# A change to a kernel

A Trainium2 kernel in raw Bass. Each change is traced through the code before it is run; then its result is given, and at the end why.

## The inputs

From the reference program:

~~~python
D_MODEL = 1024
BATCH = 1
SEQ = 256
DEPTH = 2
N_MIXERS = 2
N_RG_LAYERS = (DEPTH + 1) // 2
N_NSA_LAYERS = DEPTH // 2
RMS_EPS = 1e-6
D_FF = 4 * D_MODEL
D_RNN = D_MODEL
RG_BLOCKS = 4
RG_BLOCK_W = D_RNN // RG_BLOCKS
CONV_W = 4
RG_C = 8.0
N_HEADS = 16
HEAD_DIM = D_MODEL // N_HEADS
N_KV_GROUPS = 4
HEADS_PER_GROUP = N_HEADS // N_KV_GROUPS
CMP_LEN = 32
CMP_STRIDE = 16
CMP_RATIO = CMP_LEN // CMP_STRIDE
SLC_LEN = 64
N_SELECT = 16
WINDOW = 512
Q_BLOCK = 128
Q_COLS = N_HEADS * HEAD_DIM
KV_COLS = N_KV_GROUPS * HEAD_DIM
GATE_COLS = 3 * N_HEADS
NSA_IN_COLS = Q_COLS + 6 * KV_COLS + GATE_COLS
ALIBI_MAX = 8.0
NEG_INF = -1e30
FORCE_BONUS = 1e4
CHUNK = 64
N_A = DEPTH // 2
N_B = DEPTH - N_A
ALPHA = (2.0 * DEPTH) ** 0.25
BETA = (8.0 * DEPTH) ** -0.25
A_HEAD_DIM = 64
A_HEADS = D_MODEL // A_HEAD_DIM
LORA_W = 64
LORA_A = 64
LORA_G = 128
GN_EPS = 64e-5
B_HEAD_DIM = 64
B_HEADS = D_MODEL // (2 * B_HEAD_DIM)
SUBLN_EPS = 1e-5
REL_BUCKETS = 32
REL_MAX_DIST = 128
def setup_inputs(seed=0):
    out = dict(first_inputs(seed))
    for name, value in second_inputs(seed + 1).items():
        if name != "x":
            out[name + "_2"] = value
    return out
def setup_inputs(seed=0):
    import zlib
    import numpy as np
    out = dict(_drawn_inputs(seed))
    spreads = {}
    factors = {'norm_mix': 4.052,
     'norm_final': 2.861,
     'rg_b_a': 8.0,
     'rg_b_x': 8.0,
     'nsa_b_gate': 51.377,
     'nsa_pe_k': 60.474,
     'nsa_pe_v': 39.862,
     'a_w1_2': 5.345,
     'a_w2_2': 5.247,
     'a_a0_2': 6.697,
     'a_lnx_g_2': 16.612,
     'a_lnx_b_2': 44.118,
     'b_lam_2': 3.976,
     'b_subln_g_2': 5.523,
     'norm_ffn': 3.864}
    for name, (base, spread) in spreads.items():
        noise = np.random.default_rng([zlib.crc32(name.encode()), seed]).standard_normal(out[name].shape)
        drawn = base * np.exp(spread * noise) if base else spread * noise
        out[name] = __import__('jax').numpy.asarray(drawn.astype(out[name].dtype))
    for name, factor in factors.items():
        out[name] = (out[name] * factor).astype(out[name].dtype)
    return out
~~~

## The kernel

This version passes the check below. Parts that the changes do not touch are left out, as marked.

~~~python
import math
from contextlib import ExitStack
import concourse.bass as bass
import numpy as np
from concourse import mybir
P = 128
D = 1024
T = 256
NC = D // P
FF = 4 * D
TILE = 4096
RING = 3
# ... lines 13 to 20 left out
DH = 64
# ... lines 22 to 34 left out
    + ["nsa_v", "nsa_c", "nsa_q0", "nsa_q1", "nsa_w1", "nsa_k", "nsa_o0", "nsa_o1"] + _mlp_tiles(1)
    + ["rw_k0", "rw_k1", "rw_lora", "rw_r0", "rw_r1", "rw_v0", "rw_v1", "rw_o0", "rw_o1"] + _mlp_tiles(2)
    + ["da_v0", "da_v1", "da_q0", "da_k0", "da_q1", "da_k1", "da_o0", "da_o1"] + _mlp_tiles(3))
# ... lines 38 to 40 left out
SPLIT_AT, HIGH_SLOT, PAIR_BEFORE = {}, {}, {}
# ... lines 42 to 44 left out
        SPLIT_AT[_name] = _n
# ... lines 46 to 67 left out
TURN, BANK, USE = {}, [], []
def _turns(name, n, first=None):
    TURN[name] = len(BANK)
# ... lines 71 to 74 left out
ACC, TR = {}, {}
def _norm_turns(i, order, transposes=True):
# ... lines 77 to 95 left out
TR[0] = {(th, n): 2 * th + n for th in range(2) for n in range(2)}
# ... lines 97 to 156 left out
def build(nc, weights, params, consts, rows, heads, t5, x_in, out):
# ... lines 158 to 164 left out
    with ctx:
# ... lines 166 to 184 left out
        act_split = over("act_split", 4, [P, NC, 2, T])
# ... lines 186 to 201 left out
        nsa_v = work[:, 7, 1024:2048].rearrange("p (k b g d) -> p k b g d", k=2, b=2, g=4)
# ... lines 203 to 207 left out
        c_pT = work[:, 10, 1024:2048].rearrange("p (h c t) -> p h c t", h=2, c=2)
# ... lines 209 to 252 left out
        def sig(name):
            if name not in sems:
                sems[name] = ctx.enter_context(nc.semaphore(name))
            return sems[name]
        ln_eps, gn_eps = nst[:, 18:19], nst[:, 38:39]
        slot_full = [sig(f"slot_full{i}") for i in range(RING)]
        bank_filled = sig("bank_filled")
# ... lines 260 to 262 left out
        weights_high, weights_split = sig("weights_high"), sig("weights_split")
# ... lines 264 to 275 left out
        def bank(q, n=512):
            return psum[:, BANK[q], 0:n]
# ... lines 278 to 283 left out
        def read_out(eng, q):
            eng.wait_ge(bank_taken[BANK[q]], USE[q] + 1)
        def tile_done(eng, name):
            if name[0:2] == "up":
                layer, b = name[2:].split("_")
                eng.wait_ge(bank_filled, TURN[("up", int(layer), int(b))] + (4 if int(b) else 3))
# ... lines 290 to 315 left out
        def _(sp):
# ... lines 317 to 323 left out
            for quarter in range(4):
                f = slice(1024 * quarter, 1024 * quarter + 1024)
                sp.dma_start(ring[:, 0, f], weights[0, :, f]).then_inc(sig(f"first_tile{quarter}"), 16)
# ... lines 327 to 341 left out
        def _(pe):
            mm = nc.tensor.matmul
            def open_bank(q):
                if USE[q]:
                    pe.wait_ge(bank_taken[BANK[q]], USE[q])
            def idle(q, n):
                for _ in range(n):
                    mm(bank(q), view(zeros[:, 0:1], [[0, P]]), view(zeros[:, 0:1], [[0, 512]]), start=True, stop=True)
# ... lines 350 to 353 left out
            def split_tile(name):
                return high[:, HIGH_SLOT[name], :], low[:, TILE_AT[name] % RING, :]
            def quarter_in(name, quarter):
                pe.wait_ge(weights_split, SPLIT_AT[name] + quarter + 1)
            def acts_in(norm, k):
                if k % 4 == 0:
                    for th in range(2):
                        read_out(pe, TR[norm][(th, k // 4)])
            def product(out, w_hi, w_lo, x_hi, x_lo, start, stop):
                mm(out, w_hi, x_hi, start=start, stop=False)
                mm(out, w_hi, x_lo, start=False, stop=False)
                return mm(out, w_lo, x_hi, start=False, stop=stop)
            def norm(i, th, warm=0, halves=(0, 1)):
                for n in halves:
                    q = TR[i][(th, n)]
                    open_bank(q)
                    if n == 0:
                        idle(q, warm)
                    pe.wait_ge(sig("normed"), 4 * i + 2 * th + n + 1)
                    for c in range(4):
                        at = 512 * n + P * c
                        src = x[:, th, at:at + P] if i >= 4 else buf(XN)[:, th * D + at:th * D + at + P]
                        last = nc.tensor.transpose(bank(q)[:, P * c:P * c + P], src, cst("ident"))
                    last.then_inc(bank_filled, 1)
            def project(name, q, src, ready=None, warm=0, beside=None, ms=range(4), second=None):
                turns = [q, second or q + 1]
                w_hi, w_lo = split_tile(name)
                for m in ms:
                    if m % 2 == 0:
                        open_bank(turns[m // 2])
                        if m == 0:
                            idle(q, warm)
                    for k in range(NC):
                        if m == 0 and k % 2 == 0:
                            quarter_in(name, k // 2)
                        if m == 0 and ready:
                            ready(k)
                        at = k * 512 + m * P
                        last = product(bank2(turns[m // 2])[:, m % 2, :], w_hi[:, at:at + P], w_lo[:, at:at + P],
                                       src[:, k, 0, :], src[:, k, 1, :], k == 0, k == NC - 1)
                        if beside:
                            beside(8 * m + k)
                    if m % 2:
                        last.then_inc(bank_filled, 1)
            def project_whole(name, q, src, ready=None, warm=0):
                w = whole_tile(name)
                for m in range(4):
                    if m % 2 == 0:
                        open_bank(q + m // 2)
                        if m == 0:
                            idle(q, warm)
                    for k in range(NC):
                        if m == 0 and ready:
                            ready(k)
# ... lines 408 to 411 left out
            def project_tokens(name, turns, src, ready=None, beside=None):
                w_hi, w_lo = split_tile(name)
                for th, q in enumerate(turns):
                    t = slice(P * th, P * th + P)
                    open_bank(q)
                    for k in range(NC):
                        if th == 0 and k % 2 == 0:
                            quarter_in(name, k // 2)
                        if ready:
                            ready(th, k)
                        f = slice(k * 512, k * 512 + 512)
                        mm(bank(q), src[:, k, 0, t], w_hi[:, f], start=(k == 0), stop=False)
                        mm(bank(q), src[:, k, 0, t], w_lo[:, f], start=False, stop=False)
                        last = mm(bank(q), src[:, k, 1, t], w_hi[:, f], start=False, stop=(k == NC - 1))
                        if beside:
                            beside(th, k)
                    last.then_inc(bank_filled, 1)
            def project_out(name, i, src, ready=None, halves=(0, 1)):
                def front(th, k):
                    if (th, k) == (1, 5):
                        norm(i, 0)
                for n in halves:
                    project_tokens(f"{name}{n}", [ACC[i][(th, n)] for th in range(2)], src,
                                   ready if n == 0 else None, front if n else None)
            def first_half(ready):
                def once(th, k):
                    if th == 0:
                        ready(k)
                return once
            def mlp(layer, warm):
                acc = ACC[2 * layer + 2]
                i = 2 * layer + 1
                first = TURN[("up", layer, 0)]
                def first_transposes(th):
                    q = first + 1 + 2 * th
                    open_bank(q)
                    pe.wait_ge(sig("first_squared"), 2 * layer + th + 1)
                    for m in range(4):
                        last = nc.tensor.transpose(bank(q)[:, P * m:P * m + P], up_sq_tokens[:, th, P * m:P * m + P],
                                                   cst("ident"))
                    last.then_inc(bank_filled, 1)
                def first_ready(th, k):
                    if k % 4 == 0:
                        read_out(pe, TR[i][(th, k // 4)])
                def first_beside(th, k):
                    at = k - 5
                    if th == 0 and at in (0, 1):
                        norm(i, 1, halves=(at,))
                    if (th, k) == (1, 4):
                        first_transposes(0)
                open_bank(first)
                idle(first, warm)
                project_tokens(f"up{layer}_0", [first, first + 2], act_split, first_ready, first_beside)
                for b in range(FBLOCKS):
                    name = f"up{layer}_{b}"
                    if b:
                        w_hi, w_lo = split_tile(name)
                    for m in range(4 if b else 0):
                        q = TURN[("up", layer, b)] + m
                        open_bank(q)
                        for k in range(NC):
                            if m == 0 and k % 2 == 0:
                                quarter_in(name, k // 2)
                            at = k * 512 + m * P
                            last = product(bank(q, T), w_hi[:, at:at + P], w_lo[:, at:at + P],
                                           act_split[:, k, 0, :], act_split[:, k, 1, :], k == 0, k == NC - 1)
                        last.then_inc(bank_filled, 1)
                    name = f"down{layer}_{b}"
                    w_hi, w_lo = split_tile(name)
                    def down(m, th, n, pairs, start, stop):
                        for i, (a, w) in enumerate(pairs):
                            f = slice(m * D + n * 512, m * D + n * 512 + 512)
# ... lines 484 to 487 left out
                    if b == 0:
                        for th in range(2):
                            for n in range(2):
                                open_bank(acc[(th, n)])
                            read_out(pe, first + 1 + 2 * th)
                            for m in range(4):
                                if th == 0:
                                    quarter_in(name, m)
                                for a, w in ((0, w_hi), (0, w_lo), (1, w_hi)):
                                    for n in range(2):
                                        last = down(m, th, n, [(a, w)], m == 0 and a == 0 and w is w_hi, False)
# ... lines 499 to 501 left out
                    elif b < FBLOCKS - 1:
                        for m in range(4):
                            quarter_in(name, m)
                            pe.wait_ge(sig("up_split"), 4 * (FBLOCKS - 1) * layer + 4 * (b - 1) + m + 1)
                            for th in range(2):
                                for a, w in ((0, w_hi), (0, w_lo), (1, w_hi)):
# ... lines 508 to 510 left out
                    else:
                        for th in range(2):
                            for n in range(2):
                                for m in range(4):
                                    if th == 0 and n == 0:
                                        quarter_in(name, m)
                                        pe.wait_ge(sig("up_split"), 4 * (FBLOCKS - 1) * layer + 4 * (b - 1) + m + 1)
                                    last = down(m, th, n, [(0, w_hi), (0, w_lo), (1, w_hi)], False, m == 3)
                                    if (th, n, m) == (1, 1, 1) and layer < 3:
                                        norm(2 * layer + 2, 0)
                                last.then_inc(bank_filled, 1)
            def project_high_first(name, q, ready):
                w_hi, w_lo = split_tile(name)
                def term(m, k, w, a, start=False, stop=False):
                    at = k * 512 + m * P
                    return mm(bank2(q + m // 2)[:, m % 2, :], w[:, at:at + P], act_split[:, k, a, :],
# ... lines 527 to 529 left out
                for k in range(NC):
                    if k % 2 == 0:
                        pe.wait_ge(weights_high, SPLIT_AT[name] + k // 2 + 1)
                    ready(k)
                    for m in range(4):
                        term(m, k, w_hi, 0, start=(k == 0 and m % 2 == 0))
                for ms in ((0, 1), (2, 3)):
                    for k in range(NC):
                        acts_in(0, k)
                        if k % 2 == 0:
                            quarter_in(name, k // 2)
                        for m in ms:
                            term(m, k, w_hi, 1)
                            last = term(m, k, w_lo, 0, stop=(k == NC - 1))
                    last.then_inc(bank_filled, 1)
            def first_high(k):
                if k % 4 == 0:
                    pe.wait_ge(sig("acts_high"), 3 + k // 4)
            pe.wait_ge(sig("zeroed"), 1)
            open_bank(TR[0][(0, 0)])
            idle(TR[0][(0, 0)], 28)
            pe.wait_ge(sig("ident_in"), 16)
            norm(0, 0)
            norm(0, 1)
            idle(TURN["rg_x0"], 2)
# ... lines 555 to 561 left out
            project("rg_x1", TURN["rg_x1"], act_split)
            def gate_blocks(i):
                w_hi, w_lo = split_tile("rg_gates")
                for quarter in range(4):
                    quarter_in("rg_gates", quarter)
                for blk in (2 * i, 2 * i + 1):
                    pe.wait_ge(sig("xc_split"), blk + 1)
                    for g in range(2):
                        q = TURN[("rg_gates", i)] + 2 * (blk % 2) + g
                        open_bank(q)
                        for m in range(2):
                            for k in range(2):
                                at = ((g * 4 + blk) * 2 + k) * 256 + m * P
                                last = product(bank2(q)[:, m, :], w_hi[:, at:at + P], w_lo[:, at:at + P],
# ... lines 576 to 579 left out
            project("rg_y0", TURN[("rg_y", 0)], act_split, ms=(0, 1))
            gate_blocks(1)
            project("rg_y0", TURN[("rg_y", 1)] - 1, act_split, ms=(2, 3))
            project("rg_y1", TURN[("rg_y", 2)], act_split)
            def hy_in(k):
                if k % 2 == 0:
                    pe.wait_ge(sig("hy_split"), k // 2 + 1)
            project_out("rg_o", 1, xc_split, first_half(hy_in))
            pe.wait_ge(sig("consts_in"), 32)
            mlp(0, 2)
            def first_values(i):
                def ready(th, k):
                    if k % 4 == 0:
                        read_out(pe, TR[i][(th, k // 4)])
                return ready
            def second_norm(i):
                def beside(th, k):
                    if (th, k) in ((0, 5), (0, 6)):
                        norm(i, 1, halves=(k - 5,))
                return beside
            project_tokens("nsa_v", [TURN["v"], TURN["v"] + 1], act_split, first_values(2), second_norm(2))
            project("nsa_c", TURN["c_in"], act_split)
            q = TURN["lam"]
            open_bank(q)
            pe.wait_ge(sig("lam_prod"), 1)
            mm(bank(q, 2), cst("mean_d", slice(0, 64)), small[0:64, SM_LAM:SM_LAM + 2],
               start=True, stop=True).then_inc(bank_filled, 1)
            project("nsa_q0", TURN["q"], act_split)
            w_cmp = whole_tile("nsa_w1")
# ... lines 609 to 620 left out
            project("nsa_q1", TURN["q"] + 2, act_split, beside=lambda step: step < 31 and compress(step))
# ... lines 622 to 625 left out
            for k in range(NC):
                f = slice(k * 48, k * 48 + 48)
                last = product(psum[0:48, BANK[q], 0:T], gate_split[:, 0, f], gate_split[:, 1, f],
                               act_split[:, k, 0, :], act_split[:, k, 1, :], k == 0, k == NC - 1)
# ... lines 630 to 649 left out
            def beside_keys(step):
                if step == 0:
# ... lines 652 to 654 left out
                    for th in range(2):
                        last = nc.tensor.transpose(bank(q)[:, th * 48:th * 48 + 48], gate_rows[:, th * P:th * P + P],
                                                   cst("ident", slice(0, 48))[:, 0:48])
# ... lines 658 to 671 left out
            project("nsa_k", TURN[("k", 0)], act_split, beside=beside_keys, second=TURN[("k", 1)])
            def nsa_scores(j):
                for th in range(2):
                    turns = [TURN[("score", j)] + 2 * th + hf for hf in range(2)]
                    for q in turns:
                        open_bank(q)
                    for br in range(2):
                        for hf, q in enumerate(turns):
                            last = mm(bank(q)[:, br * T:br * T + P * (th + 1)],
                                      chunks(NSA_Q)[half(hf), j, th * P:th * P + P],
                                      nsa_k[half(hf), br, j // 4, 0:P * (th + 1)], start=True, stop=True)
                            if br:
                                last.then_inc(bank_filled, 1)
            def compressed_transposes():
                pe.wait_ge(sig("c_probs"), 1)
                for hf in range(2):
                    q = TURN["c_pT"] + hf
                    open_bank(q)
                    for c in range(2):
                        for th in range(2):
                            last = nc.tensor.transpose(
                                bank(q)[:, (c * 2 + th) * P:(c * 2 + th) * P + P],
                                c_p[:, hf, th, 4 * c:4 * c + 4, :].rearrange("p a b -> p (a b)"), cst("ident"))
                    last.then_inc(bank_filled, 1)
            def nsa_transposes(j):
                for hf in range(2):
                    u = 2 * j + hf
                    pe.wait_ge(sig("probs_scaled"), 2 * u + 2)
                    for br in range(2):
                        q = TURN[("pT", j)] + 2 * hf + br
                        open_bank(q)
                        for at, th, kb in ((0, 0, 0), (1, 1, 0), (2, 1, 1)):
                            last = nc.tensor.transpose(bank(q)[:, at * P:at * P + P],
                                                       nsa_s[:, u % 6, th, br, kb * P:kb * P + P], cst("ident"))
                        last.then_inc(bank_filled, 1)
            def nsa_values(j):
# ... lines 708 to 710 left out
                for turn in range(4):
                    read_out(pe, TURN[("pT", j)] + turn)
                o = [psum[half(hf), BANK[q], :] for hf in range(2)]
                for hf in range(2):
                    mm(o[hf][:, 0:T], c_v[32 * i:32 * i + NCMP, hf, c, :], c_pT[32 * i:32 * i + NCMP, hf, c, :],
                       start=True, stop=False)
                for br in range(2):
                    for hf in range(2):
                        mm(o[hf][:, P:T], nsa_v[:, 1, br, 2 * c + hf, :], nsa_pT[:, (2 * j + hf) % 4, br, T:T + P],
                           start=False, stop=False)
                    for hf in range(2):
                        last = mm(o[hf][:, 0:T], nsa_v[:, 0, br, 2 * c + hf, :], nsa_pT[:, (2 * j + hf) % 4, br, 0:T],
# ... lines 723 to 728 left out
            for j in range(11):
# ... lines 730 to 735 left out
                if j == 3:
                    for i in range(2):
                        read_out(pe, TURN["c_pT"] + i)
# ... lines 739 to 742 left out
            project_out("nsa_o", 3, act_split, first_half(heads_in))
            mlp(1, 2)
            def lora_up(q, w, at, n, out_rows, src, ready):
                pe.wait_ge(sig("mixed"), 4 * ready - 4)
# ... lines 747 to 761 left out
            def head_sums(q0, src, ready=None, counts=None):
                for i in range(4):
                    q = q0 + i
                    if ready:
                        pe.wait_ge(sig(ready), counts[i])
# ... lines 767 to 769 left out
            def head_rows(q, src, ready, counts):
                open_bank(q)
                for c in range(NC):
                    if c % 2 == 0:
                        pe.wait_ge(sig(ready), counts[c // 2])
# ... lines 775 to 798 left out
            idle(q, 7)
            for th in range(2):
                t = slice(P * th, P * th + P)
                for m in range(4):
                    for k in range(NC):
# ... lines 804 to 807 left out
                        if th == 0 and (m, k) in ((2, 1), (2, 3)):
                            norm(4, 1, halves=(k // 2,))
# ... lines 810 to 813 left out
            lora_up(TURN["w_h"], w, 0, 64, slice(0, 64), chunks(RW_MIX_W), 2)
            lora_up(TURN["a_h"], w, 512, 64, slice(64, 128), chunks(RW_MIX_A), 3)
            lora_up(TURN["g_h"], w, 1024, 128, slice(0, 128), chunks(RW_MIX_G), 4)
            lora_down(TURN["w_z"], w, 2048, slice(0, 64), lora_h[0:64, 0, :], TURN["w_h"])
            lora_down(TURN["a_z"], w, 2048, slice(64, 128), lora_h[64:128, 0, :], TURN["a_h"])
            head_rows(TURN["kk"], chunks(RW_TMP), "kk_sq", [1, 1, 2, 2])
            lora_down(TURN["g_z"], w, 3072, slice(0, 128), lora_h[:, 1, :], TURN["g_h"])
# ... lines 821 to 866 left out
            for l in range(1, LEVELS):
                for i in range(4):
# ... lines 869 to 871 left out
                    elif i == 0:
# ... lines 873 to 902 left out
            for tc in range(NT):
                q = TURN[("wkv_g", tc)]
                def heads(q, terms, first=True, final=True):
                    if first:
                        open_bank(q)
                    for c in range(NC):
                        for i, term in enumerate(terms):
                            for hf in range(2):
                                lhsT, rhs = term(half(hf), c)
                                last = mm(psum[half(hf), BANK[q], c * CH:c * CH + CH], lhsT, rhs,
                                          start=(first and i == 0 and c == 0), stop=(final and i == len(terms) - 1),
# ... lines 914 to 935 left out
            for n in range(2):
                w_hi, w_lo = split_tile(f"rw_o{n}")
                for th in range(2):
                    q, t = ACC[5][(th, n)], slice(P * th, P * th + P)
                    open_bank(q)
                    for k in range(NC):
                        if th == 0 and k % 2 == 0:
                            quarter_in(f"rw_o{n}", k // 2)
                        if n == 0 and k % 4 == 0:
                            pe.wait_ge(sig("y_split"), 4 * th + 3 + k // 4)
                        f = slice(k * 512, k * 512 + 512)
                        src = y_parts[k // 4]
                        mm(bank(q), src[:, k % 4, 0, t], w_hi[:, f], start=(k == 0), stop=False)
                        mm(bank(q), src[:, k % 4, 0, t], w_lo[:, f], start=False, stop=False)
                        last = mm(bank(q), src[:, k % 4, 1, t], w_hi[:, f], start=False, stop=(k == NC - 1))
                        if (n, th, k) == (0, 0, 4):
                            turn_heads(NT - 1)
                        if (n, th, k) == (1, 1, 5):
                            norm(5, 0)
                    last.then_inc(bank_filled, 1)
            mlp(2, 2)
            v = TURN["da_v"]
            project_tokens("da_v0", [v, v + 1], act_split, first_values(6), second_norm(6))
            project_tokens("da_v1", [v + 2, v + 3], act_split)
            def beside_queries(step):
                at = {2: 0, 7: 1, 12: 2, 18: 3, 23: 4, 28: 5}
                if step in at:
                    i = at[step]
                    if i == 0:
                        pe.wait_ge(sig("bias_in"), 32)
                    q = TURN[("bias", i)]
# ... lines 967 to 979 left out
            def da_transposes(u, warm=0):
                q = TURN[("dpT", u)]
                open_bank(q)
                idle(q, warm)
# ... lines 984 to 1013 left out
            def out_chunk(k):
                w_hi, w_lo = split_tile("da_o0")
                quarter_in("da_o0", k // 2)
                read_out(pe, TURN[("dot", k)])
                f = slice(k * 512, k * 512 + 512)
                for th in range(2):
                    q = ACC[7][(th, 0)]
                    t = slice(P * th, P * th + P)
                    if k == 0:
                        open_bank(q)
                    for i, (a, w) in enumerate(((0, w_hi), (0, w_lo), (1, w_hi))):
                        last = mm(bank(q), act_split[:, k, a, t], w[:, f], start=(k == 0 and i == 0),
# ... lines 1026 to 1028 left out
            project("da_q0", TURN[("da_q", 0)], act_split, beside=beside_queries, second=TURN[("da_q", 1)])
            project("da_k0", TURN[("da_k", 0)], act_split)
            project("da_q1", TURN[("da_q", 2)], act_split, beside=early_heads, second=TURN[("da_q", 3)])
            project("da_k1", TURN[("da_k", 2)], act_split, beside=lambda step: early_heads(32 + step),
# ... lines 1033 to 1061 left out
            idle(ACC[7][(0, 1)], 4)
            out_chunk(6)
            idle(ACC[7][(0, 1)], 4)
            out_transposes(7)
            idle(ACC[7][(0, 1)], 4)
            out_chunk(7)
            project_out("da_o", 7, act_split, halves=(1,))
            mlp(3, 2)
        @block.scalar
        def _(act):
# ... lines 1072 to 1076 left out
            def split(name, quarters=range(4)):
                n = TILE_AT[name]
                for quarter in quarters:
                    if n == 0:
                        act.wait_ge(sig(f"first_tile{quarter}"), 16)
                    elif quarter == 0:
                        act.wait_ge(slot_full[n % RING], 16 * (n // RING + (1 if n % RING else 0)))
                        if PAIR_BEFORE[name]:
                            tile_done(act, PAIR_BEFORE[name])
                    f = slice(1024 * quarter, 1024 * quarter + 1024)
                    A(high[:, HIGH_SLOT[name], f], ring[:, n % RING, f], ACT.Copy).then_inc(weights_high, 1)
# ... lines 1088 to 1105 left out
            def acts_high(i, th, n):
# ... lines 1107 to 1109 left out
            def norm(i, next_tile=None):
                def out(th):
                    for n in range(2):
                        if i == 4:
                            q = TR[4][(th, n)]
                            filled(q)
                            taken(A(chunks(RW_X8)[:, 4 * n:4 * n + 4, P * th:P * th + P], bank2(q, 4), ACT.Copy), q)
                        elif i < 8:
                            acts_high(i, th, n)
                if i == 0:
                    for th, n in ((0, 0), (0, 1), (1, 0)):
                        square(i, th, n)
                    root(i, 0)
                    square(i, 1, 1)
                    root(i, 1)
                    split(next_tile, [0, 1])
                    out(0)
                    out(1)
                    split(next_tile, [2, 3])
                    return
                order = sorted(ACC[i], key=lambda tn: ACC[i][tn])
                for half in order[0:2]:
                    if i < 5:
                        square(i, *half)
                if next_tile:
                    split(next_tile)
                if i < 5 and order[2] == (0, 1):
                    square(i, 0, 1)
                root(i, 0)
                if i < 5 and order[2] == (1, 0):
                    square(i, 1, 0)
                out(0)
                if i < 5:
                    square(i, 1, 1)
                root(i, 1)
                if i % 2:
                    split(f"down{i // 2}_0", [0, 1, 2])
                out(1)
            def mlp(layer, next_tile):
                def first_relu(th):
                    q = TURN[("up", layer, 0)] + 2 * th
                    filled(q)
                    taken(A(up_relu_tokens[:, th, :], bank(q), ACT.Relu), q)
                def first_high(th):
                    q = TURN[("up", layer, 0)] + 1 + 2 * th
                    filled(q)
                    done(A(up_split[:, :, 0, P * th:P * th + P], bank2(q, 4), ACT.Copy), "first_high")
                first_relu(0)
                split(f"down{layer}_0", [3])
                first_high(0)
                first_relu(1)
                split(f"up{layer}_1", [0, 1])
                first_high(1)
                split(f"up{layer}_1", [2, 3])
                for b in range(1, FBLOCKS):
                    for m in range(4):
                        split(f"down{layer}_{b}", [m])
                        q = TURN[("up", layer, b)] + m
                        filled(q)
                        taken(A(up_relu[:, m, :], bank(q, T), ACT.Relu), q)
                        act.wait_ge(sig("up_squared"), 4 * (FBLOCKS - 1) * layer + 4 * (b - 1) + m + 1)
                        A(up_split[:, m, 0, :], up_sq[:, m, :], ACT.Copy).then_inc(sig("up_high"), 1)
                    if b < FBLOCKS - 1:
                        split(f"up{layer}_{b + 1}")
                    elif next_tile:
                        split(next_tile)
            def values_high(dst, src, i, ready, name):
                act.wait_ge(sig(ready), i + 1)
# ... lines 1178 to 1479 left out
            def out_high(u):
                q = TURN[("dot", u)]
                filled(q)
                done(A(act_split[:, u, 0, :], bank(q, T), ACT.Copy, scale=small[:, SM_GSUB:SM_GSUB + 1]), "o_high")
# ... lines 1484 to 1530 left out
            norm(7, "up3_0")
            mlp(3, None)
            norm(8)
        @block.vector
        def _(dve):
# ... lines 1536 to 1542 left out
            def split(name, quarters=range(4)):
                n = TILE_AT[name]
                for quarter in quarters:
                    dve.wait_ge(weights_high, SPLIT_AT[name] + quarter + 1)
                    f = slice(1024 * quarter, 1024 * quarter + 1024)
                    V.tensor_tensor(low[:, n % RING, f], ring[:, n % RING, f],
                                    high[:, HIGH_SLOT[name], f].bitcast(f32), ALU.subtract).then_inc(weights_split, 1)
# ... lines 1550 to 1552 left out
            def add_in(i, th, n):
                q = ACC[i][(th, n)]
                filled(q)
                if i < 5:
                    taken(V.tensor_tensor(xt(th, n), xt(th, n), bank(q), ALU.add), q)
                else:
                    taken(V.scalar_tensor_tensor(xt(th, n), xt(th, n), ALPHA, bank(q), ALU.mult, ALU.add), q)
                    settle()
                    step(V.bn_stats(stat(i, th, 6 * n, 6), xt(th, n)))
# ... lines 1562 to 1576 left out
            def apply(i, th):
                dve.wait_ge(sig("norm_rstd"), 2 * i + th + 1)
                for n in range(2):
                    f = slice(512 * n, 512 * n + 512)
# ... lines 1581 to 1589 left out
            def acts_low(i, th, n):
                q = TR[i][(th, n)]
                dve.wait_ge(sig("acts_high"), 4 * (i if i < 4 else i - 1) + 2 * th + n + 1)
                t, c = slice(P * th, P * th + P), slice(4 * n, 4 * n + 4)
                taken(V.tensor_tensor(act_split[:, c, 1, t], bank2(q, 4), act_split[:, c, 0, t].bitcast(f32),
                                      ALU.subtract), q)
            def norm(i, next_tile=None, beside=None):
                if i == 0:
                    stats(i, 0)
                    stats(i, 1)
                    dve.wait_ge(sig("first_row_in"), 16)
                    apply(i, 0)
                    apply(i, 1)
                    split(next_tile, [0])
                    for th in range(2):
                        for n in range(2):
                            acts_low(i, th, n)
                    split(next_tile, [1, 2, 3])
                    return
                order = sorted(ACC[i], key=lambda tn: ACC[i][tn])
                for th, n in order[0:2]:
                    add_in(i, th, n)
                if next_tile:
                    split(next_tile)
                if order[2] == (0, 1):
                    add_in(i, 0, 1)
                dve.wait_ge(sig("rows_in"), 16 * i)
                stats(i, 0)
                apply(i, 0)
                if order[2] == (1, 0):
                    add_in(i, 1, 0)
                if i not in (4, 8):
                    acts_low(i, 0, 0)
                    acts_low(i, 0, 1)
                add_in(i, 1, 1)
                if beside:
                    beside(0)
                stats(i, 1)
                if beside:
                    beside(1)
                apply(i, 1)
                if i % 2:
                    split(f"down{i // 2}_0", [0, 1])
                if i not in (4, 8):
                    acts_low(i, 1, 0)
                    acts_low(i, 1, 1)
            def mlp(layer, next_tile):
                def first_square(th):
                    read_out(dve, TURN[("up", layer, 0)] + 2 * th)
                    r = up_relu_tokens[:, th, :]
                    done(V.tensor_tensor(up_sq_tokens[:, th, :], r, r, ALU.mult), "first_squared")
                def first_low(th):
                    q = TURN[("up", layer, 0)] + 1 + 2 * th
                    dve.wait_ge(sig("first_high"), 2 * layer + th + 1)
                    t = slice(P * th, P * th + P)
                    taken(V.tensor_tensor(up_split[:, :, 1, t], bank2(q, 4), up_split[:, :, 0, t].bitcast(f32),
                                          ALU.subtract), q)
                first_square(0)
                split(f"down{layer}_0", [2, 3])
                first_low(0)
                first_square(1)
                split(f"up{layer}_1", [0, 1])
                first_low(1)
                split(f"up{layer}_1", [2, 3])
                for b in range(1, FBLOCKS):
                    for m in range(4):
                        split(f"down{layer}_{b}", [m])
                        q = TURN[("up", layer, b)] + m
                        at = 4 * (FBLOCKS - 1) * layer + 4 * (b - 1) + m + 1
                        read_out(dve, q)
                        V.tensor_tensor(up_sq[:, m, :], up_relu[:, m, :], up_relu[:, m, :],
                                        ALU.mult).then_inc(sig("up_squared"), 1)
                        dve.wait_ge(sig("up_high"), at)
                        V.tensor_tensor(up_split[:, m, 1, :], up_sq[:, m, :], up_split[:, m, 0, :].bitcast(f32),
                                        ALU.subtract).then_inc(sig("up_split"), 1)
                    if b < FBLOCKS - 1:
                        split(f"up{layer}_{b + 1}")
                    elif next_tile:
                        split(next_tile)
            def values_low(dst, src, i, ready, name):
                dve.wait_ge(sig(ready), i + 1)
                c = slice(2 * i, 2 * i + 2)
# ... lines 1672 to 1676 left out
            norm(0, "rg_x0")
# ... lines 1678 to 1703 left out
            def xc_low(i):
                dve.wait_ge(sig("xc_high"), i + 1)
                c = slice(2 * i, 2 * i + 2)
# ... lines 1707 to 1727 left out
            def gated_input(i):
                s = slice(i * 1024, i * 1024 + 1024)
# ... lines 1730 to 1733 left out
            def decay_square(i):
                s = slice(i * 1024, i * 1024 + 1024)
# ... lines 1736 to 1746 left out
            for i in range(2):
                s = slice(i * 1024, i * 1024 + 1024)
# ... lines 1749 to 1758 left out
            def hy(i):
# ... lines 1760 to 1763 left out
                c = slice(2 * i, 2 * i + 2)
# ... lines 1765 to 1771 left out
            hy(2)
            hy_low(1)
            hy(3)
            split("rg_o0", [2, 3])
            hy_low(2)
            hy_low(3)
            split("rg_o1")
            norm(1, "up0_0")
            mlp(0, "nsa_v")
            dve.wait_ge(sig("consts_in"), 32)
            norm(2)
            split("nsa_c")
            dve.wait_ge(sig("gate_high"), 1)
            done(V.tensor_tensor(gate_split[:, 1, :], col("w_gate", 0, 8 * 48), gate_split[:, 0, :].bitcast(f32),
                                 ALU.subtract), "gate_split")
            done(V.tensor_scalar(small[:, SM_BGATE:SM_BGATE + 1], col("b_gate"), 0.5, None, ALU.mult), "gate_bias")
            step(V.memset(buf(10)[:, 0:1024], 0.0))
            split("nsa_q0")
            for kv in range(2):
# ... lines 1791 to 1806 left out
            for hf in range(2):
                q = TURN["c_v"] + hf
                filled(q)
                for i in range(4):
                    r = slice(32 * i, 32 * i + NCMP)
# ... lines 1812 to 1817 left out
            def logits(j):
                if j >= 3:
                    filled(TURN[("pT", j - 3)] + 3)
                elif j == 2:
# ... lines 1822 to 1876 left out
            for j in range(12):
# ... lines 1878 to 1883 left out
                if j >= 4:
                    q = TURN[("pv", j - 4)]
                    dve.wait_ge(sig("heads_high"), j - 3)
                    taken(V.tensor_tensor(act_split[:, j - 4, 1, :], bank(q, T), act_split[:, j - 4, 0, :].bitcast(f32),
                                          ALU.subtract), q)
                if 2 <= j <= 9:
                    for hf, br in ((0, 0), (0, 1), (1, 0)):
                        q = TURN[("pT", j - 2)] + 2 * hf + br
# ... lines 1892 to 1894 left out
            norm(3, "up1_0")
            mlp(1, None)
            def shift_keys(th, n):
                c, at = slice(4 * n, 4 * n + 4), P * th + (0 if th else 1)
                read_out(dve, TR[4][(th, n)])
# ... lines 1900 to 1906 left out
                t = slice(P * th, P * th + P)
# ... lines 1908 to 1992 left out
            for i in range(4):
                s = slice(512 * i, 512 * i + 512)
# ... lines 1995 to 2044 left out
            def heads_out(tc, i):
                q = TURN[("wkv_turned", tc)]
                c, t = slice(4 * i, 4 * i + 4), slice(tc * CH, tc * CH + CH)
# ... lines 2048 to 2057 left out
            def heads_low(tc):
                for i in range(2):
                    dve.wait_ge(sig("y_high"), 2 * tc + i + 1)
                    t = slice(tc * CH, tc * CH + CH)
# ... lines 2062 to 2084 left out
                dve.wait_ge(sig("gn_rstd"), tc + 1)
                taken(V.tensor_tensor(y_norm, bank2(q, NC), view(y_var[:, tc, :], [[1, NC], [0, CH]]), ALU.mult), q)
            split("rw_o1", [0])
            for i in range(2):
                heads_out(NT - 1, i)
            heads_low(NT - 1)
            split("rw_o1", [1, 2, 3])
            norm(5, "up2_0")
            mlp(2, "da_v0")
            norm(6)
            def bias_in(i):
                q = TURN[("bias", i)]
                filled(q)
                taken(V.tensor_copy(buf(9, 2)[:, 512 * i:512 * i + 512], bank(q)), q)
            split("da_v1")
            split("da_q0")
            split("da_k0", [0])
            for i in range(6):
# ... lines 2103 to 2113 left out
            def head_logits(u):
                if u >= 4:
                    filled(TURN[("dpT", u - 4)])
                for sub in range(2):
                    q = TURN[("dscore", u)] + sub
                    filled(q)
                    for th in range(2):
                        f = slice(P * th, P + T * th)
# ... lines 2122 to 2143 left out
            def out_low(u):
                q = TURN[("dot", u)]
                dve.wait_ge(sig("o_high"), u + 1)
                taken(V.scalar_tensor_tensor(act_split[:, u, 1, :], bank(q, T), small[:, SM_GSUB:SM_GSUB + 1],
                                             act_split[:, u, 0, :].bitcast(f32), ALU.mult, ALU.subtract), q)
# ... lines 2149 to 2175 left out
            norm(7, "up3_0")
            mlp(3, None)
            norm(8)
        @block.gpsimd
        def _(pool):
# ... lines 2181 to 2209 left out
            pool.wait_ge(bank_filled, TURN[("up", 0, 2)])
# ... lines 2211 to 2269 left out
    for hf in range(2):
        for th in range(2):
# ... lines 2272 to 2296 left out
def _weights(i):
# ... lines 2298 to 2305 left out
    order = np.concatenate([np.arange(h * DH, h * DH + DH) for h in _head_order()])
# ... lines 2307 to 2346 left out
    for layer in range(DEPTH):
# ... lines 2348 to 2365 left out
~~~

## The check

Each version is built for the chip and then run in the instruction-level simulator with its race detector on. The run must end, and the outputs must be finite and agree with the reference within bounds. A version can fail by a data race, a semaphore race, a deadlock, NaN or inf, wrong values, a read of memory that it has not written, or a refusal by the build. The simulator fills memory that was never written with NaN and refuses most reads of bytes that still belong to an earlier tile.

## Change 1, to the kernel above

~~~diff
--- before.py
+++ after.py
@@ -426,6 +426,30 @@
                         if beside:
                             beside(th, k)
                     last.then_inc(bank_filled, 1)
+            def first_tile(name, turns, i, beside):
+                w_hi, w_lo = split_tile(name)
+                for th, q in enumerate(turns):
+                    t = slice(P * th, P * th + P)
+                    open_bank(q)
+                    for step in range(3 * NC):
+                        k = step % NC
+                        f = slice(k * 512, k * 512 + 512)
+                        if step < NC:
+                            if th == 0 and k % 2 == 0:
+                                pe.wait_ge(weights_high, SPLIT_AT[name] + k // 2 + 1)
+                            if k % 4 == 0:
+                                pe.wait_ge(sig("acts_high"), 4 * (i if i < 4 else i - 1) + 2 * th + k // 4 + 1)
+                            mm(bank(q), act_split[:, k, 0, t], w_hi[:, f], start=(k == 0), stop=False)
+                        elif step < 2 * NC:
+                            if k % 4 == 0:
+                                read_out(pe, TR[i][(th, k // 4)])
+                            mm(bank(q), act_split[:, k, 1, t], w_hi[:, f], start=False, stop=False)
+                        else:
+                            if th == 0 and k % 2 == 0:
+                                quarter_in(name, k // 2)
+                            last = mm(bank(q), act_split[:, k, 0, t], w_lo[:, f], start=False, stop=(k == NC - 1))
+                        beside(th, step)
+                    last.then_inc(bank_filled, 1)
             def project_out(name, i, src, ready=None, halves=(0, 1)):
                 def front(th, k):
                     if (th, k) == (1, 5):
@@ -433,6 +457,11 @@
                 for n in halves:
                     project_tokens(f"{name}{n}", [ACC[i][(th, n)] for th in range(2)], src,
                                    ready if n == 0 else None, front if n else None)
+            def second_norm(i):
+                def beside(th, step):
+                    if (th, step) in ((0, 18), (0, 21)):
+                        norm(i, 1, halves=((step - 18) // 3,))
+                return beside
             def first_half(ready):
                 def once(th, k):
                     if th == 0:
@@ -450,18 +479,13 @@
                         last = nc.tensor.transpose(bank(q)[:, P * m:P * m + P], up_sq_tokens[:, th, P * m:P * m + P],
                                                    cst("ident"))
                     last.then_inc(bank_filled, 1)
-                def first_ready(th, k):
-                    if k % 4 == 0:
-                        read_out(pe, TR[i][(th, k // 4)])
-                def first_beside(th, k):
-                    at = k - 5
-                    if th == 0 and at in (0, 1):
-                        norm(i, 1, halves=(at,))
-                    if (th, k) == (1, 4):
+                def first_beside(th, step):
+                    second_norm(i)(th, step)
+                    if (th, step) == (1, 14):
                         first_transposes(0)
                 open_bank(first)
                 idle(first, warm)
-                project_tokens(f"up{layer}_0", [first, first + 2], act_split, first_ready, first_beside)
+                first_tile(f"up{layer}_0", [first, first + 2], i, first_beside)
                 for b in range(FBLOCKS):
                     name = f"up{layer}_{b}"
                     if b:
@@ -587,17 +611,7 @@
             project_out("rg_o", 1, xc_split, first_half(hy_in))
             pe.wait_ge(sig("consts_in"), 32)
             mlp(0, 2)
-            def first_values(i):
-                def ready(th, k):
-                    if k % 4 == 0:
-                        read_out(pe, TR[i][(th, k // 4)])
-                return ready
-            def second_norm(i):
-                def beside(th, k):
-                    if (th, k) in ((0, 5), (0, 6)):
-                        norm(i, 1, halves=(k - 5,))
-                return beside
-            project_tokens("nsa_v", [TURN["v"], TURN["v"] + 1], act_split, first_values(2), second_norm(2))
+            first_tile("nsa_v", [TURN["v"], TURN["v"] + 1], 2, second_norm(2))
             project("nsa_c", TURN["c_in"], act_split)
             q = TURN["lam"]
             open_bank(q)
@@ -955,7 +969,7 @@
                     last.then_inc(bank_filled, 1)
             mlp(2, 2)
             v = TURN["da_v"]
-            project_tokens("da_v0", [v, v + 1], act_split, first_values(6), second_norm(6))
+            first_tile("da_v0", [v, v + 1], 6, second_norm(6))
             project_tokens("da_v1", [v + 2, v + 3], act_split)
             def beside_queries(step):
                 at = {2: 0, 7: 1, 12: 2, 18: 3, 23: 4, 28: 5}
@@ -1606,22 +1620,33 @@
                             acts_low(i, th, n)
                     split(next_tile, [1, 2, 3])
                     return
+                def quarter(n):
+                    if next_tile:
+                        split(next_tile, [n])
                 order = sorted(ACC[i], key=lambda tn: ACC[i][tn])
-                for th, n in order[0:2]:
-                    add_in(i, th, n)
-                if next_tile:
-                    split(next_tile)
-                if order[2] == (0, 1):
-                    add_in(i, 0, 1)
+                add_in(i, *order[0])
+                if i % 2:
+                    add_in(i, *order[1])
+                quarter(0)
+                if i in (5, 7):
+                    quarter(1)
+                add_in(i, 0, 1)
+                if i < 5:
+                    quarter(1)
                 dve.wait_ge(sig("rows_in"), 16 * i)
                 stats(i, 0)
                 apply(i, 0)
+                if i == 6:
+                    quarter(1)
                 if order[2] == (1, 0):
                     add_in(i, 1, 0)
+                quarter(2)
                 if i not in (4, 8):
                     acts_low(i, 0, 0)
                     acts_low(i, 0, 1)
                 add_in(i, 1, 1)
+                if i < 5:
+                    quarter(3)
                 if beside:
                     beside(0)
                 stats(i, 1)
@@ -1777,9 +1802,9 @@
             hy_low(3)
             split("rg_o1")
             norm(1, "up0_0")
-            mlp(0, "nsa_v")
+            mlp(0, None)
             dve.wait_ge(sig("consts_in"), 32)
-            norm(2)
+            norm(2, "nsa_v")
             split("nsa_c")
             dve.wait_ge(sig("gate_high"), 1)
             done(V.tensor_tensor(gate_split[:, 1, :], col("w_gate", 0, 8 * 48), gate_split[:, 0, :].bitcast(f32),
@@ -2090,8 +2115,8 @@
             heads_low(NT - 1)
             split("rw_o1", [1, 2, 3])
             norm(5, "up2_0")
-            mlp(2, "da_v0")
-            norm(6)
+            mlp(2, None)
+            norm(6, "da_v0")
             def bias_in(i):
                 q = TURN[("bias", i)]
                 filled(q)
~~~

### Trace

1. The hunks in diff order.
 - PE gains `first_tile`, whose 24 steps per token half are hi×hi, lo×hi (activation low), then hi×lo. It waits on `weights_high`, `acts_high`, `bank_taken` and `weights_split`.
 - `second_norm` moves up and fires at steps 18 and 21 of th 0.
 - `mlp` uses `first_tile` for `up{layer}_0`, with `first_transposes(0)` at (1, 14).
 - `nsa_v` and `da_v0` use `first_tile`.
 - DVE `norm` replaces the whole `split(next_tile)` with single `quarter(n)` calls between `add_in`, `stats`, `apply` and `acts_low`. These touch `low` and `weights_split`.
 - DVE `mlp(0, None)` with `norm(2, "nsa_v")`, and `mlp(2, None)` with `norm(6, "da_v0")`, move those splits later.

2. Is the sum in `first_tile` complete? Step 0 is `start=(k == 0)` on w_hi with activation part 0. Steps 8 to 15 use part 1 with w_hi, and steps 16 to 23 use part 0 with w_lo and stop at k=7. These are the same 24 products on one bank, with one start. The slice `k*512` ends at 4096. The operands are those of `project_tokens`, so legality does not change. Closed.

3. Are the activations ready? For i=1, th=0, k=0 the wait is `acts_high` >= 4*1+0+0+1 = 5; at k=4 it is 6; for th=1 it is 7 and 8. For i=6 the base is 4*5 = 20, so 21 to 24. DVE `acts_low` uses the identical formula. The low part is read only after `read_out(pe, TR[i][(th, k // 4)])` at steps 8 and 12, and that increment sits on the `acts_low` subtraction. Closed by those waits.

4. Can the later transposes block? At (0, 18), `norm(i, 1, halves=(0,))` waits for `normed` 4i+3, which comes from DVE `apply(i, 1)`. Before that `apply`, DVE needs `acts_low(i, 0, *)`, whose banks were filled by the first-half transposes, and `add_in(i, 1, 1)`, whose bank was filled by the previous projection. The th=1 activations are first wanted after step 23, so the transposes come in time. `first_transposes(0)` at (1, 14) waits for `first_squared`. DVE raises it after `acts_low(i, 1, *)` and after ACT's relu of the th=0 bank, whose `then_inc` precedes th=1. The bank-turn order is also kept: both transposes precede the th=0 increment, and the squares' transpose follows it. No cycle here.

5. Which quarters does DVE `norm` now issue? The order is `quarter(0)`; `if i in (5, 7): quarter(1)`; `if i < 5: quarter(1)`; `if i == 6: quarter(1)`; `quarter(2)`; `if i < 5: quarter(3)`.
 - i=1, 2, 3: 0, 1, 2, 3, so four increments.
 - i=5: 0, 1, 2.
 - i=6: 0, 1, 2.
 - i=7: 0, 1, 2.
 Is quarter 3 issued elsewhere for i >= 5? The hunk header says 22 lines become 33, which matches 17 added and 6 removed, so the hunk is complete. After `apply(i, 1)` the kept lines split only `down{i // 2}_0`. The call sites give `norm(5, "up2_0")` then `mlp(2, None)`, and `mlp` splits down2_0 [2, 3], up2_1 and so on, never up2_0. Quarter 3 of `up2_0` therefore has no producer.

6. The first effect, with S = `SPLIT_AT["up2_0"]`. The scheme is four counts per split tile, as `quarter_in` waits for `SPLIT_AT[name] + quarter + 1`. After `norm(5)`'s quarters `weights_split` is S+3. PE at th 0, step 22 waits for S+4. DVE next runs `split("down2_0", [0, 1])`, whose first increment gives S+4. PE goes on and reads `low` quarter 3 of up2_0's slot, which still holds the residual of the tile three earlier. Could this be a read of unwritten memory? The slot was written in the passing layers, and one `low` buffer is reused in place with no tile ownership, so NaN or a refusal does not arise. That earlier write is ordered, so the stale read is not a race either; it is a silent small error in the product.

7. Does the shortfall stop the machine inside layer 2? Every later wait now needs one more increment than its own quarter gives. `quarter_in("down2_0", 3)` needs S+8, given by up2_1 quarter 0. DVE reaches that after `first_low(0)` and `first_square(1)`, neither of which needs down2_0's product. A middle block: the wait for quarter 3 of down2_b is met by up2_{b+1} quarter 0, which DVE issues at the end of loop b. `up_split` for m=3 comes before it and depends on up banks, already filled. ACT's half depends on `PAIR_BEFORE` and slot loads, whose definitions are left out; nothing printed shows an earlier block here.

8. The last block, b = FBLOCKS-1. PE runs th=0, n=0, m=3 and calls `quarter_in(name, 3)`, needing the count after four full quarters. DVE has issued all four quarters of this tile, but the running total is one short. The next increment used to be able to come from `elif next_tile: split(next_tile)`. The call is now `mlp(2, None)`, so there is none.

9. What does DVE do next? It enters `norm(6, "da_v0")`, whose first action is `add_in(i, *order[0])`, with `filled(q)` on an accumulator bank of `ACC[6]`. The first group PE closes in this block is (0, 0), with `last.then_inc(bank_filled, 1)` after m=3. PE cannot issue that m=3 product until `weights_split` rises. DVE's next rise is `quarter(0)`, placed after `add_in`. PE waits for DVE and DVE waits for PE. ACT cannot help: it only raises `weights_high` in `split`, and DVE's `split` is the only printed increment of `weights_split`.

10. Remaining places. `norm(2, "nsa_v")` issues four quarters, and its first `add_in` finds `weights_split` complete for down0's last tile, since layer 0 had no loss. `nsa_v`'s quarter 3 comes before `stats(2, 1)`, so step 22 is fed. For even i, `order[1]` is (0, 1), covered by `add_in(i, 0, 1)`. For odd i it is (1, 0), followed by (0, 1). No bank is added twice or missed.

11. Ranking. The stale residual in up2_0 comes first in time, but it raises nothing while running and would show only in a final comparison. The count is short on every schedule, and the cycle at the end of `mlp(2, None)` follows whichever engine is faster, so the run should never reach the comparison. The forecast is a hang, with PE at quarter 3 of the last down tile of layer 2 and DVE at the first `add_in` of `norm(6)`.

Verdict before the run: it deadlocks (chance of passing: 3 in 100).

### Result

The version read memory that it had not written, or went out of bounds.

~~~text
RuntimeError: Attempt to read data for sbuf tensor w_low_49 (id: 14) accessed memory that's potentially conflicting with
  - ring (line 167, 
~~~

## Trying a fix

Step 5 found it: `norm(5, "up2_0")` never issues quarter 3. Step 6's read at S+4 likely explains `w_low_49 (id: 14)`: it meets bytes still owned by `ring`, allocated at left-out line 167, likely shared memory. The message is cut there. Quarter 3 is owed for i = 5, 6, 7.

~~~diff
--- before.py
+++ after.py
@@ -1646,6 +1646,5 @@
                     acts_low(i, 0, 1)
                 add_in(i, 1, 1)
-                if i < 5:
-                    quarter(3)
+                quarter(3)
                 if beside:
                     beside(0)
~~~

Every `norm` with a next tile now gives four increments in tile order, so `up2_0`, `da_v0` and `up3_0` regain quarter 3 and all later counts line up. DVE issues it before `apply(i, 1)`, which the transposes at step 18 await, so step 22 is fed. ACT splits that whole tile before `root(i, 0)` or in the preceding `mlp`, so no cycle appears. What remains is a hidden fault in left-out calls or in the longer use of `w_hi`. Chance of passing: 86 in 100.

The patched version passed the check.

The pass bears out that the missing quarter was the fault. It does not prove the overlay of `low` on `ring`, a guess at left-out lines, and the patched version was not run on a chip. The forecast's "in the preceding `mlp`" also rests on left-out scalar-engine calls. The patch cures the fault for i = 5, 6 and 7. It gives up only the freedom to place quarter 3 later there; no other place to mend shows.

## Why change 1 failed

The code's own count decides: `quarter_in` waits for `SPLIT_AT[name] + quarter + 1`, which names the right quarter only if every split tile gives four increments in order. Before the change `split(next_tile)` gave all four.

A chip would be harmed: by the code, the low product of `up2_0` for k = 6 and 7 uses whatever the slot holds, under the overlay nearly the full weight instead of its residual (not run).

The trace in hindsight. Step 6 found the early read, then closed it wrongly: "still holds the residual of the tile three earlier" and "NaN or a refusal does not arise". That took `low` for a separate buffer without evidence. The subtraction writes `low[:, n % RING, f]` from `ring[:, n % RING, f]`, the same slot and slice, so an in-place overlay had to stay open. The check also refuses most reads of bytes that still belong to an earlier tile, and a new load into the ring slot would put such bytes there under an overlay. "A silent small error" is unsupported for the same reason: raw weights would give a large one.

Step 11 saw that this read comes first, yet ranked the later hang above it because the read "raises nothing while running", which the message refutes. The hang of steps 8 and 9 follows from the printed counts but was never reached (not run). The patched version does not have it: all four quarters are issued, so the total is whole before `norm(6, "da_v0")`. The recounts in step 5 hold.

To carry over. When a whole-tile split is broken into conditional quarters, list the quarters issued for every value of the condition. Where one is missing, follow the first consumer whose cumulative wait a later tile's increment meets, and ask what its slot holds, an overlay with the source included.
